# A change to a kernel

A Trainium2 kernel in raw Bass. Each change is traced through the code before it is run; then its result is given, and at the end why.

## The inputs

From the reference program:

~~~python
D_MODEL = 1024
BATCH = 1
SEQ = 256
DEPTH = 1
NORM_EPS = 1e-5
ATT_HEAD_DIM = 128
ATT_HEADS_PER_GROUP = 4
DILATED_GROUPS = ((128, 1), (512, 4), (2048, 16))
N_ATT_GROUPS = len(DILATED_GROUPS)
N_ATT_HEADS = N_ATT_GROUPS * ATT_HEADS_PER_GROUP
ATT_OUT_WIDTH = ATT_HEADS_PER_GROUP * ATT_HEAD_DIM
REL_BUCKETS = 32
REL_MAX_DIST = 2048
RET_HEADS = 4
RET_DK = 128
RET_DV = 256
RET_CHUNK = 128
ROPE_BASE = 10000.0
PROJ_SPLITS = (
    N_ATT_HEADS * ATT_HEAD_DIM, N_ATT_HEADS * ATT_HEAD_DIM, N_ATT_HEADS * ATT_HEAD_DIM,
    RET_HEADS * RET_DK, RET_HEADS * RET_DK,
    RET_HEADS * RET_DV, RET_HEADS * RET_DV,
    D_MODEL, D_MODEL,
)
PROJ_WIDTH = sum(PROJ_SPLITS)
PROJ_OFFSETS = tuple(int(v) for v in np.cumsum(PROJ_SPLITS)[:-1])
N_EXPERTS = 32
TOP_K = 4
D_EXPERT = 1024
SWIGLU_LIMIT = 7.0
SWIGLU_ALPHA = 1.702
MOE_BLOCK = 256
kernel_name = "hybrid_dilated_retention_moe_block"
_drawn_inputs = setup_inputs
def setup_inputs(seed: int = 0) -> dict:
    key = jax.random.key(seed)
    ks = jax.random.split(key, 16)
    D = D_MODEL
    nrm = jax.random.normal
    ret_w = RET_HEADS * RET_DV
    return {
        "x": nrm(ks[0], (BATCH, SEQ, D), jnp.float32),
        "norm_mix_g": 1.0 + 0.02 * nrm(ks[1], (DEPTH, D), jnp.float32),
        "w_in": nrm(ks[2], (DEPTH, D, PROJ_WIDTH), jnp.float32) * D ** -0.5,
        "rel_bias": 0.5 * nrm(ks[3], (REL_BUCKETS, N_ATT_HEADS), jnp.float32),
        "w_att_branch": nrm(ks[4], (DEPTH, ATT_OUT_WIDTH, D), jnp.float32) * ATT_OUT_WIDTH ** -0.5,
        "w_ret_branch": nrm(ks[5], (DEPTH, ret_w, D), jnp.float32) * ret_w ** -0.5,
        "w_out": nrm(ks[6], (DEPTH, D, D), jnp.float32) * D ** -0.5,
        "norm_ffn_g": 1.0 + 0.02 * nrm(ks[7], (DEPTH, D), jnp.float32),
        "w_router": nrm(ks[8], (DEPTH, D, N_EXPERTS), jnp.float32) * D ** -0.5,
        "b_router": 0.01 * nrm(ks[9], (DEPTH, N_EXPERTS), jnp.float32),
        "w1": nrm(ks[10], (DEPTH, N_EXPERTS, D, 2 * D_EXPERT), jnp.float32) * D ** -0.5,
        "b1": 0.01 * nrm(ks[11], (DEPTH, N_EXPERTS, 2 * D_EXPERT), jnp.float32),
        "w2": nrm(ks[12], (DEPTH, N_EXPERTS, D_EXPERT, D), jnp.float32) * D_EXPERT ** -0.5,
        "b2": 0.01 * nrm(ks[13], (DEPTH, N_EXPERTS, D), jnp.float32),
        "norm_final_g": 1.0 + 0.02 * nrm(ks[14], (D,), jnp.float32),
    }
def setup_inputs(seed=0):
    import zlib
    import numpy as np
    out = dict(_drawn_inputs(seed))
    spreads = {}
    factors = {'b1': 8.0, 'b2': 8.0, 'norm_final_g': 2.874}
    for name, (base, spread) in spreads.items():
        noise = np.random.default_rng([zlib.crc32(name.encode()), seed]).standard_normal(out[name].shape)
        drawn = base * np.exp(spread * noise) if base else spread * noise
        out[name] = jnp.asarray(drawn.astype(out[name].dtype))
    for name, factor in factors.items():
        out[name] = (out[name] * factor).astype(out[name].dtype)
    return out
~~~

## The kernel

This version passes the check below. Parts that the changes do not touch are left out, as marked.

~~~python
from contextlib import ExitStack
import numpy as np
import concourse.bass as bass
from concourse import mybir
ALU = mybir.AluOpType
ACT = mybir.ActivationFunctionType
AX = mybir.AxisListType
F32 = mybir.dt.float32
F32R = mybir.dt.float32r
BF16 = mybir.dt.bfloat16
I32 = mybir.dt.int32
U32 = mybir.dt.uint32
P = 128
D = 1024
T = 256
KC = D // P
TT = T // P
EPS = 1e-5
HALF = 512
# ... lines 20 to 28 left out
N_EXP = 32
TOP_K = 4
F = 1024
CAP = 64
FQ = F // P
LIMIT = 7.0
ALPHA = 1.702
MAX_EXTRA = 16
W1_UNITS = 4
# ... lines 38 to 43 stand in the diff
              7680, 8192, 8704, 9216]
N_GROUPS = len(GROUP_COLS)
QK_GROUPS = 8
W_BUFS = 2
UNITS = 4
LAST_UNIT = N_GROUPS * UNITS
def host_constants():
    f = np.float32
    p = np.arange(P)
    t = np.arange(T)
# ... lines 54 to 65 left out
    before = (p[:, None] < p[None, :]).astype(f)
# ... lines 67 to 85 left out
def hybrid_block_kernel(nc, x_in, g_mix, w_in, rel_bias, w_att, w_ret, w_out, g_ffn, w_router, b_router,
                        w1, b1, w2, b2, g_final, c_early, c_lasting, c_decay, c_onehot, c_mask, c_item,
                        c_expert, out):
    with ExitStack() as ctx:
        def sb(name, shape, dt=F32):
            return ctx.enter_context(nc.sbuf_tensor(name, shape, dt))
        def sem(name):
            return ctx.enter_context(nc.semaphore(name))
        ps = ctx.enter_context(nc.psum_tensor("ps", [P, 8, HALF], F32))
        psf = ps[:, :, :].rearrange("p b n -> p (b n)")
        def bank(b, n=1):
            return psf[:, b * HALF:(b + n) * HALF]
        w1_ring = sb("w1_ring", [P, KC, 2 * F])
        w1_ring_end = nc.sbuf_base
        w2_ring = sb("w2_ring", [P, FQ, D])
        w1_flat = w1_ring[:, :, :].rearrange("p k n -> p (k n)")
        w2_flat = w2_ring[:, :, :].rearrange("p k n -> p (k n)")
        win = [w1_flat[:, b * KC * HALF:(b + 1) * KC * HALF].rearrange("p (k n) -> p k n", k=KC)
# ... lines 104 to 115 stand in the diff
        gain = sb("gain", [P, D])
        lasting = sb("lasting", [P, 5 * P])
        before_bf = sb("before_bf", [P, P], BF16)
        ones_bf = sb("ones_bf", [P, P], BF16)
        wr_sb = sb("wr_sb", [P, KC, N_EXP])
# ... lines 121 to 123 left out
        g_col = sb("g_col", [P, KC])
        small = sb("small", [P, 192])
        bias_sb = sb("bias_sb", [P, 2 * F + D], BF16)
# ... lines 127 to 129 left out
        qk = A_QK[:, 0:8192].rearrange("p (g c t) -> p g c t", g=QK_GROUPS, c=4)
        early = A_QK[:, 8192:8192 + 640]
        rot, cosT, sinT = early[:, 0:P], early[:, P:P + T], early[:, P + T:P + 2 * T]
        gateA = A_QK[:, 0:2048].rearrange("p (c t) -> p c t", c=KC)
        gateR = A_QK[:, 2048:4096].rearrange("p (c t) -> p c t", c=KC)
        retT = A_QK[:, 4096:6144].rearrange("p (c t) -> p c t", c=KC)
        watt = A_QK[:, 6144:10240].rearrange("p (c n) -> p c n", c=4)
        vA = A_W[:, 0:3072].rearrange("p (t n) -> p t n", t=TT)
        vR = A_W[:, 3072:5120].rearrange("p (t n) -> p t n", t=TT)
        wout = A_W[:, 0:8192].rearrange("p (k n) -> p k n", k=KC)
        rel_sb = A_W[0:REL_BUCKETS, 7168:7168 + N_ATT_HEADS]
        onehot_sb = A_W[0:REL_BUCKETS, 7200:7584]
        mask_sb = A_W[0:N_ATT_HEADS, 7584:7968]
        tab_sb = w2_flat[0:N_ATT_HEADS, 7168:7552]
        ptb = A_PT[:, 0:2304].rearrange("p (b g q) -> p b g q", b=2, g=GROUPS)
        mergedT = gr[:, :, :].rearrange("p a n -> p (a n)").rearrange("p (c t) -> p c t", c=KC)
        toep = w2_flat[:, 0:3072].rearrange("p (h c) -> p h c", h=N_ATT_HEADS)
        decay = w2_flat[:, 3072:4096].rearrange("p (h i) -> p h i", h=RH)
        probs = w2_flat[:, 4096:6400].rearrange("p (b g k) -> p b g k", b=2, g=GROUPS)
# ... lines 149 to 186 stand in the diff
        negmax = small[:, 8:16]
        denom = small[:, 16:24]
        rden = small[:, 24:32]
        bns = small[:, 32:80].rearrange("p (g s) -> p g s", g=8)
# ... lines 191 to 193 left out
        ssq2 = small[:, 112:116]
# ... lines 195 to 207 left out
        s_win = [[sem(f"w_in_loaded{b}_{half}") for half in range(2)] for b in range(W_BUFS)]
# ... lines 209 to 253 left out
        s_wo = sem("w_out_done")
        s_x2 = sem("residual_ready")
        s_x2sq = sem("residual_squares_summed")
# ... lines 257 to 262 left out
        s_lg = sem("logits_done")
# ... lines 264 to 276 left out
        s_rest = sem("xn_rests_ready")
        s_mid = sem("xn_middle_parts")
        s_rest2 = sem("xn_second_rests_ready")
        s_rest2v = sem("xn_last_second_rest_ready")
        s_lo = sem("xn_low_parts")
# ... lines 282 to 289 stand in the diff
                self.sel2 = sem(f"{name}_second_bias_row_chosen")
                self.slots = sem(f"{name}_slots_ready")
                self.wslots = sem(f"{name}_gated_slots_ready")
# ... lines 293 to 298 left out
                self.ate = sem(f"{name}_act_transposed_stored")
                self.ye = sem(f"{name}_y_stored")
                self.sw = sem(f"{name}_scatter_transposed")
                self.swe = sem(f"{name}_scatter_stored")
                self.chain = sem(f"{name}_vector_steps")
# ... lines 304 to 317 stand in the diff
            return rows_of(view)[:, :, ::-1]
        def by_unit_row(view):
            return view.rearrange("q (u p j) -> q u j p", p=P, j=W1_ROWS)
        def in_unit_rows(view):
            return view.rearrange("q (u j p) -> q u j p", p=P, j=W1_ROWS)
        HALVES = [(t, h, slice(h * HALF, (h + 1) * HALF)) for t in range(TT) for h in range(2)]
# ... lines 324 to 331 left out
        def _(sp):
            for t in range(TT):
                sp.dma_start(xb[:, t, :], x_in[t * P:(t + 1) * P, :]).then_inc(s_x[t], 16)
            sp.dma_start(gain[:, :], bass.AP(g_mix.tensor, 0, [[0, P], [1, D]])).then_inc(s_gain, 16)
            sp.dma_start(lasting[:, :], c_lasting).then_inc(s_last, 16)
            def load_win(g):
                if g >= W_BUFS:
                    sp.wait_ge(s_wl, UNITS * (g - W_BUFS + 1))
                for half in range(2):
                    src = w_in[half * HALF:(half + 1) * HALF, GROUP_COLS[g]:GROUP_COLS[g] + HALF]
                    sp.dma_start(win[g % W_BUFS][:, 4 * half:4 * half + 4, :],
                                 src.rearrange("(k p) n -> p k n", p=P)).then_inc(s_win[g % W_BUFS][half], 16)
            for g in range(17):
# ... lines 345 to 350 left out
                if g == 2:
                    for part in range(3):
                        rows = slice(part * N_EXP, (part + 1) * N_EXP)
                        sp.dma_start(bias_f[rows, 0:2 * F], b1).then_inc(s_bload, 16)
                        sp.dma_start(bias_f[rows, 2 * F:2 * F + D], b2).then_inc(s_bload, 16)
# ... lines 356 to 359 left out
            for half in range(2):
                sp.dma_start(wret[:, 4 * half:4 * half + 4, :],
                             w_ret[half * HALF:(half + 1) * HALF, :].rearrange("(k p) n -> p k n", p=P))\
                    .then_inc(s_wret, 16)
# ... lines 364 to 401 stand in the diff
                with sp.Fori(0, n) as i:
# ... lines 403 to 411 stand in the diff
            sp.wait_ge(s_out, 16 * 2 * TT)
        @block.gpsimd
        def _(pool):
# ... lines 415 to 420 left out
            for c in range(3):
                cols = slice(c * D, (c + 1) * D)
                if c:
                    pool.wait_ge(s_bias, 4 * c)
                pool.tensor_copy(bias[:, cols], bias_f[:, cols]).then_inc(s_bias, 1)
                for part in (1, 2):
                    rows = slice(part * N_EXP, (part + 1) * N_EXP)
# ... lines 428 to 431 left out
                    pool.tensor_copy(bias[rows, cols], bias_f[rows, cols]).then_inc(s_bias, 1)
                rows = slice(2 * N_EXP, 3 * N_EXP)
# ... lines 434 to 437 left out
                pool.tensor_copy(bias[rows, cols], bias_f[rows, cols]).then_inc(s_bias, 1)
            pool.wait_ge(s_bias, 12)
            pool.wait_ge(s_gain, 32)
            def gain_residual(t):
                for h in range(2):
                    pool.wait_ge(s_x2, 2 * t + h + 1)
                    cols = slice(h * HALF, (h + 1) * HALF)
                    pool.tensor_tensor(in_unit_rows(xg[:, t, cols]), in_unit_rows(x2[:, t, cols]),
                                       by_unit_row(gain[:, cols]), ALU.mult).then_inc(s_xg, 1)
            def second_rest(n, t, h):
                cols = slice(h * HALF, (h + 1) * HALF)
                pool.wait_ge(s_mid, n + 1)
                pool.tensor_tensor(rest[:, t, cols], rest[:, t, cols], xs[:, 1, t, cols], ALU.subtract)\
                    .then_inc(s_rest2, 1)
            gain_residual(0)
            gain_residual(1)
# ... lines 454 to 459 stand in the diff
        def _(act):
            def store_projection(g):
                b = 2 * (g % 2)
                act.wait_ge(s_wu, UNITS * (g + 1))
                if g < GROUPS:
                    act.activation(turned(A_QK[:, g * 1024:(g + 1) * 1024]), rows_of(bank(b, 2)), ACT.Copy)\
                        .then_inc(s_proje, 1)
                elif g < 8:
                    act.activation(A_QK[:, g * 1024:(g + 1) * 1024], bank(b, 2), ACT.Copy).then_inc(s_proje, 1)
                elif g < 11:
                    act.activation(vA[:, :, (g - 8) * HALF:(g - 7) * HALF], ps[:, b:b + 2, :], ACT.Copy).then_inc(s_proje, 1)
                elif g < 13:
                    act.activation(vR[:, :, (g - 11) * HALF:(g - 10) * HALF], ps[:, b:b + 2, :], ACT.Copy).then_inc(s_proje, 1)
                elif g < 15:
                    act.activation(gr[:, :, (g - 13) * HALF:(g - 12) * HALF], ps[:, b:b + 2, :], ACT.Silu).then_inc(s_proje, 1)
# ... lines 475 to 477 left out
            def high(u):
                raw, hi, _ = unit_views(u)
# ... lines 480 to 488 left out
            for t in range(TT):
# ... lines 490 to 492 left out
                act.activation(gr[:, 0, :], xb[:, t, :], ACT.Square, accum_out=ssq[:, t:t + 1]).then_inc(s_sq, 1)
# ... lines 494 to 500 left out
            act.dma_start(gain[:, :], bass.AP(g_ffn.tensor, 0, [[0, P], [1, D]])).then_inc(s_gain, 16)
            store_and_split(0)
            act.dma_start(decay, c_decay.rearrange("p (h i) -> p h i", h=RH)).then_inc(s_decay, 16)
            act.dma_start(wr_sb[:, :, :].rearrange("p (u j) e -> p u j e", j=W1_ROWS),
                          w_router.rearrange("(u p j) e -> p u j e", p=P, j=W1_ROWS)).then_inc(s_small, 16)
            act.dma_start(br_sb[:, :], bass.AP(b_router.tensor, 0, [[0, P], [1, N_EXP]])).then_inc(s_small, 16)
            act.dma_start(item_sb[:, :], c_item).then_inc(s_small, 16)
            act.dma_start(expert_sb[:, :], c_expert).then_inc(s_small, 16)
            with nc.allow_non_contiguous_dma(reason="1024 words, off the critical path"):
                act.dma_start(g_col[:, :].rearrange("p (u j) -> p u j", j=W1_ROWS),
                              g_ffn.rearrange("(u p j) -> p u j", p=P, j=W1_ROWS)).then_inc(s_small, 16)
# ... lines 512 to 516 left out
            act.dma_start(toep, bass.AP(scratch.tensor, 0, [[1, P], [384, N_ATT_HEADS], [1, T]])).then_inc(s_toep, 16)
            for g in range(3, 5):
                store_and_split(g)
            def exps(s):
                act.wait_ge(s_max, s + 1)
                act.activation(probs[:, s % 2, :, 0:P], probs[:, s % 2, :, 0:P], ACT.Exp,
                               bias=negmax[:, 2 * s:2 * s + 1], accum_out=denom[:, 2 * s:2 * s + 1]).then_inc(s_exp, 1)
                act.activation(probs[:, s % 2, :, P:384], probs[:, s % 2, :, P:384], ACT.Exp,
                               bias=negmax[:, 2 * s + 1:2 * s + 2],
                               accum_out=denom[:, 2 * s + 1:2 * s + 2]).then_inc(s_exp, 1)
            def store_pt(s):
                for g in range(GROUPS):
# ... lines 529 to 531 left out
                    act.activation(ptb[:, s % 2, g, :], ps[:, 4 + g, 0:384], ACT.Copy).then_inc(s_pte, 1)
# ... lines 533 to 554 left out
            def high_out(k):
                raw, hi, _ = wout_views(k)
# ... lines 557 to 565 left out
            for k in range(UNITS, KC):
                high_out(k)
            def square(n):
                t, h, cols = HALVES[n]
# ... lines 570 to 576 stand in the diff
                act.wait_ge(s_xg, n + 1)
                act.wait_ge(s_r2, t + 1)
                act.activation(xs[:, 0, t, cols], xg[:, t, cols], ACT.Copy, scale=rstd[:, t:t + 1]).then_inc(s_hi, 1)
            def middle_part(n):
                t, h, cols = HALVES[n]
                act.wait_ge(s_rest, n + 1)
                act.activation(xs[:, 1, t, cols], rest[:, t, cols], ACT.Copy).then_inc(s_mid, 1)
            def low_part(n):
                t, h, cols = HALVES[n]
                act.wait_ge(*((s_rest2, n + 1) if n < 3 else (s_rest2v, 1)))
                act.activation(xs[:, 2, t, cols], rest[:, t, cols], ACT.Copy).then_inc(s_lo, 1)
            def root(t):
                act.wait_ge(s_ms2, t + 1)
                act.activation(rstd[:, t:t + 1], rstd[:, t:t + 1], ACT.Sqrt, scale=1.0 / D).then_inc(s_root2, 1)
# ... lines 591 to 612 left out
            for t in range(TT):
                act.activation(by_unit_row(bank(4 + 2 * t, 2)), in_unit_rows(x2[:, t, :]), ACT.Copy).then_inc(s_res, 1)
            act.wait_ge(s_tk, 1)
            for t in range(TT):
                act.activation(gexp[:, t, :], top[:, 8 * t:8 * t + 4], ACT.Exp, bias=lowest[:, t, :],
                               accum_out=gden[:, t:t + 1]).then_inc(s_tke, 1)
            act.wait_ge(s_xg, 2 * TT)
            act.dma_start(gain[:, :], bass.AP(g_final.tensor, 0, [[0, P], [1, D]])).then_inc(s_gain, 16)
            def store_x(s, i):
                act.wait_ge(s.gathered, i + 1)
                act.activation(XT.rearrange("p k s -> p (k s)"), bank(2), ACT.Copy).then_inc(s.x, 1)
            def sigmoid(s, i):
                act.wait_ge(s.g, i + 1)
                act.activation(sg, gl, ACT.Sigmoid, scale=ALPHA).then_inc(s.sig, 1)
            def store_act(s, i):
                act.wait_ge(s.at, i + 1)
                act.activation(actT, bank(2), ACT.Copy).then_inc(s.ate, 1)
# ... lines 630 to 652 left out
            for t in range(TT):
                act.wait_ge(*((s_scattered, N_EXP + 1) if t else (s_first, 1)))
                act.activation(junk, bank(4 + 2 * t, 2), ACT.Square, accum_out=ssum[:, t:t + 1]).then_inc(s_lsq, 1)
# ... lines 656 to 659 left out
        def _(pe):
# ... lines 661 to 670 left out
            def project(g):
# ... lines 672 to 674 left out
                for u in range(UNITS):
# ... lines 676 to 679 left out
                    for kk in range(2):
                        k = 2 * u + kk
                        first, last = k == 0, k == KC - 1
# ... lines 683 to 763 left out
            pe.matmul(ps[0:N_ATT_HEADS, 7, 0:384], rel_sb, onehot_sb, start=True, stop=True).then_inc(s_tabp, 1)
# ... lines 765 to 818 left out
            def transpose_x2(t):
                for h in range(2):
                    pe.wait_ge(s_x2, 2 * t + h + 1)
# ... lines 822 to 825 left out
            def logits(t):
# ... lines 827 to 830 left out
                mm.then_inc(s_lg, 1)
# ... lines 832 to 837 left out
            for t in range(TT):
# ... lines 839 to 845 left out
                mm.then_inc(s_wo, 1)
            pe.wait_ge(s_wr, KC)
# ... lines 848 to 852 left out
            pe.matmul(ps[:, 3, 0:32], before_bf[:, :], mask_bf[:, 0, :], start=True, stop=True)
            pe.matmul(ps[:, 3, 32:64], before_bf[:, :], mask_bf[:, 1, :], start=True, stop=False)
            pe.matmul(ps[:, 3, 32:64], ones_bf[:, :], mask_bf[:, 0, :], start=False, stop=True)
            pe.matmul(ps[:, 3, 64:96], ones_bf[:, :], mask_bf[:, 0, :], start=True, stop=False)
            pe.matmul(ps[:, 3, 64:96], ones_bf[:, :], mask_bf[:, 1, :], start=False, stop=True).then_inc(s_pos, 1)
            def gather(s, i):
                pe.wait_ge(s.slots, i + 1)
                for k in range(KC):
                    for part in range(3):
                        for t in range(TT):
# ... lines 863 to 884 stand in the diff
                    mm = pe.transpose(ps[:, 2, j * P:(j + 1) * P], act_sb[:, j * P:(j + 1) * P], ident)
                mm.then_inc(s.at, 1)
            def transpose_slots(s, i):
                pe.wait_ge(s.wslots, i + 1)
                for t in range(TT):
                    mm = pe.transpose(ps[:, 2, t * P:(t + 1) * P], s_w[:, t, :], ident)
                mm.then_inc(s.sw, 1)
            def down_bias(s, i):
                pe.wait_ge(s.sel2, i + 1)
                pe.wait_ge(s.ate, i + 1)
# ... lines 895 to 926 stand in the diff
                    mm = pe.matmul(bank(4 + 2 * t + c), sc_w[rows, t * P:(t + 1) * P], y_sb[rows, :], start=False,
                                   stop=True, skip_group_check=True)
                return mm
            def scatter(s, i):
                pe.wait_ge(s.ye, i + 1)
                pe.wait_ge(s.swe, i + 1)
                for t in range(TT):
                    mm = scatter_tile(t)
                mm.then_inc(s_scattered, 1)
            def scatter_last(s, i):
                pe.wait_ge(s.ye, i + 1)
                pe.wait_ge(s.swe, i + 1)
                scatter_tile(0).then_inc(s_first, 1)
                scatter_tile(1).then_inc(s_scattered, 1)
# ... lines 941 to 976 stand in the diff
            chain = [0]
            def link(ins):
                chain[0] += 1
                ins.then_inc(s_dve, 1)
                dve.wait_ge(s_dve, chain[0])
            def root_mean_square():
                dve.wait_ge(s_sq, TT)
                dve.tensor_scalar(rstd, ssq, 1.0 / D, EPS, ALU.mult, ALU.add).then_inc(s_ms, 1)
# ... lines 985 to 1006 left out
            dve.tensor_tensor(tab_sb, ps[0:N_ATT_HEADS, 7, 0:384], mask_sb, ALU.add).then_inc(s_tabd, 1)
# ... lines 1008 to 1048 left out
            def store_att(s):
                dve.wait_ge(s_pv, s + 1)
                dve.tensor_copy(turned(attT[:, s, :]), rows_of(ps[:, 7, 0:T])).then_inc(s_pve, 1)
# ... lines 1052 to 1061 left out
            for h in range(RH):
                dve.wait_ge(s_rs, h + 1)
                dve.tensor_tensor(st[:, h, 0:T], ps[:, 4 + h, 0:T], decay[:, h, :], ALU.mult)
                dve.tensor_tensor(st[:, h, T:384], ps[:, 4 + h, T:384], decay[:, h, 0:P], ALU.mult).then_inc(s_rse, 1)
# ... lines 1066 to 1084 left out
            for t in range(TT):
# ... lines 1086 to 1090 left out
                for h in range(RH):
                    n = 4 * t + h
                    last = dve.scalar_tensor_tensor(gr[:, t, h * DV:(h + 1) * DV], ret_head(t, h), mv[:, n, 0:1],
# ... lines 1094 to 1123 left out
            def residual(t):
                dve.wait_ge(s_x[t], 32)
                dve.wait_ge(s_wo, t + 1)
                for h in range(2):
                    cols = slice(h * HALF, (h + 1) * HALF)
                    dve.tensor_tensor(in_unit_rows(x2[:, t, cols]), by_unit_row(xb[:, t, cols]),
                                      by_unit_row(bank(4 + 2 * t + h)), ALU.add).then_inc(s_x2, 1)
            def residual_scale(t):
                dve.wait_ge(s_x2sq, 2 * t + 2)
# ... lines 1133 to 1137 left out
            def first_rest(n):
                t, h, cols = HALVES[n]
# ... lines 1140 to 1155 left out
            for t in range(TT):
                dve.wait_ge(s_lg, t + 1)
                last = dve.scalar_tensor_tensor(lg[t], ps[:, t, 0:N_EXP], rstd[:, t:t + 1],
# ... lines 1159 to 1169 left out
            dve.tensor_reduce(mask_bf[:, :, :], chosen.rearrange("p t j e -> p t e j"), AX.X, ALU.max).then_inc(s_mask, 1)
            dve.tensor_reduce(mask_f, chosen.rearrange("p t j e -> p t e j"), AX.X, ALU.max).then_inc(s_maskf, 1)
# ... lines 1172 to 1213 left out
            link(dve.tensor_scalar(lists[0:1, 64:80], lists[0:1, 64:80], float(P - 1), None, ALU.min))
            dve.tensor_copy(list_i[0:1, 16:32], lists[0:1, 64:80])
            for b in range(1, 4):
                last = dve.tensor_scalar(lists[0:1, 80:96] if b == 1 else lists[0:1, 96 + 16 * (b - 2):112 + 16 * (b - 2)],
                                         lists[0:1, 64:80], float(b * N_EXP), -float(N_EXP), ALU.is_ge, ALU.mult)
            link(last)
            for b in range(3):
                link(dve.tensor_tensor(lists[0:1, 64:80], lists[0:1, 64:80], lists[0:1, 80 + 16 * b:96 + 16 * b], ALU.add))
            dve.tensor_copy(list_i[0:1, 32:48], lists[0:1, 64:80]).then_inc(s_table, 1)
            dve.wait_ge(s_table, 1)
            def gated_slots(s, i, col):
                for t in range(TT):
                    last = dve.tensor_scalar(s_w[:, t, :], slot_ids, posm[:, t, bass.ds(col, 1)],
                                             gates[:, t, bass.ds(col, 1)], ALU.is_equal, ALU.mult)
                last.then_inc(s.wslots, 1)
# ... lines 1229 to 1236 stand in the diff
                dve.wait_ge(s.g, i + 1)
                dve.scalar_tensor_tensor(ul, ul, 1.0, gl, ALU.add, ALU.mult).then_inc(s.chain, 1)
                dve.wait_ge(s.chain, i * 2 + 2)
                dve.wait_ge(s.sig, i + 1)
                dve.tensor_tensor(act_sb.rearrange("s (j p) -> s j p", j=W2_ROWS),
# ... lines 1242 to 1248 stand in the diff
                dve.tensor_copy(sc_w, ps[:, 2, 0:T]).then_inc(s.swe, 1)
            dve.wait_ge(s_res, TT)
            choose_bias(sel1, main.sel1, 0)
# ... lines 1252 to 1277 stand in the diff
                dve.wait_ge(s_scattered, N_EXP + 1)
                dve.wait_ge(main.sel1, N_EXP)
                dve.wait_ge(main.sel2, N_EXP)
                with dve.Fori(0, n) as i:
                    item = dve.value_load(list_i[0:1, bass.ds(i + 16, 1)], min_val=0, max_val=P - 1)
                    choose_bias(sel1, extra.sel1, item)
# ... lines 1284 to 1291 stand in the diff
            dve.wait_ge(s_gain, 48)
            for n, (t, h, cols) in enumerate(HALVES):
                if h == 0:
                    dve.wait_ge(s_lroot, t + 1)
                    link(dve.reciprocal(ssum[:, t:t + 1], ssum[:, t:t + 1]))
                dve.scalar_tensor_tensor(xb[:, t, cols], bank(4 + 2 * t + h), ssum[:, t:t + 1], gain[:, cols],
                                         ALU.mult, ALU.mult).then_inc(s_fin, 1)
_INS = ["x", "norm_mix_g", "w_in", "rel_bias", "w_att_branch", "w_ret_branch", "w_out", "norm_ffn_g",
        "w_router", "b_router", "w1", "b1", "w2", "b2", "norm_final_g"]
# ... lines 1301 to 1321 left out
~~~

## The check

Each version is built for the chip and then run in the instruction-level simulator with its race detector on. The run must end, and the outputs must be finite and agree with the reference within bounds. A version can fail by a data race, a semaphore race, a deadlock, NaN or inf, wrong values, a read of memory that it has not written, or a refusal by the build. The simulator fills memory that was never written with NaN and refuses most reads of bytes that still belong to an earlier tile. The race detector takes semaphore waits and drains, with what follows from them, as order. Queue order serves between TensorE's matmuls and transposes, except in the row-tile case below; on another engine it does not order a compute instruction's write after an earlier compute instruction's read, whatever the distance. It also counts as data races, when nothing orders them, two engines on one PSUM bank and 32-partition quadrant, reads included; two matmuls from different row tiles of one tiling mode into one bank and quadrant; and two Pool instructions in which different Q7 cores both read or both write the same 16 partitions, the cores being counted from each operand's start partition. A wait on an engine's compute instruction covers its earlier compute instructions. Most reads of SBUF or PSUM bytes last written under another tensor's name are refused, padding included.

## Change 1, to the kernel above

~~~diff
--- before.py
+++ after.py
@@ -38,6 +38,11 @@
 W1_ROWS = KC // W1_UNITS
 W2_UNITS = 2
 W2_ROWS = FQ // W2_UNITS
+E_UNITS = W1_UNITS + W2_UNITS
+UNIT_WORDS = W1_ROWS * 2 * F
+RING = 9
+TRIPLE = 3
+N_UNITS = N_EXP * E_UNITS
 BIAS_ROWS = 3 * N_EXP
 GROUP_COLS = [0, 512, 1024, 1536, 2048, 2560, 4608, 5120,
               3072, 3584, 4096, 5632, 6144, 6656, 7168,
@@ -104,12 +109,15 @@
                for b in range(W_BUFS)]
         w_parts = nc.alloc_sbuf_tensor_at("w_parts", [P, UNITS, 2, 2, HALF], F32R, offset=w1_ring_end - 4 * UNITS * 4 * HALF)
         xb = sb("xb", [P, TT, D])
+        behind_xb = nc.alloc_sbuf_tensor_at("behind_xb", [P, UNIT_WORDS], F32, offset=nc.sbuf_base - 4 * TT * D)
         hT_lo = nc.alloc_sbuf_tensor_at("hT_lo", [P, KC, T], F32R, offset=nc.sbuf_base - 4 * TT * D)
         A_QK = sb("A_QK", [P, 8192 + 2048])
         mergedT_lo = nc.alloc_sbuf_tensor_at("mergedT_lo", [P, KC, T], F32R, offset=nc.sbuf_base - 4 * 10240)
+        behind_gates = nc.alloc_sbuf_tensor_at("behind_gates", [P, UNIT_WORDS], F32, offset=nc.sbuf_base - 4 * 10240 + 4 * 2048)
         A_W = sb("A_W", [P, 8192])
         hT_hi = nc.alloc_sbuf_tensor_at("hT_hi", [P, KC, T], F32R, offset=nc.sbuf_base - 4 * 8192 + 4 * 5120)
         A_PT = sb("A_PT", [P, 2304])
+        behind_merged = nc.alloc_sbuf_tensor_at("behind_merged", [P, UNIT_WORDS], F32, offset=nc.sbuf_base - 4 * 2304)
         mergedT_hi = nc.alloc_sbuf_tensor_at("mergedT_hi", [P, KC, T], F32R, offset=nc.sbuf_base - 4 * 2304)
         gr = sb("gr", [P, TT, D])
         attT = sb("attT", [P, SLOTS, T])
@@ -149,38 +157,39 @@
         st = w2_flat[:, 6400:7936].rearrange("p (h i) -> p h i", h=RH)
         rtmp = w2_flat[:, 4096:5120]
         wret = w2_flat.rearrange("p (k n) -> p k n", k=KC)
-        chosen = A_QK[:, 0:TT * TOP_K * N_EXP].rearrange("p (t j e) -> p t j e", t=TT, j=TOP_K)
-        weighed = A_QK[:, 512:512 + TT * TOP_K * N_EXP].rearrange("p (t j e) -> p t j e", t=TT, j=TOP_K)
-        mask_f = A_QK[:, 1024:1088].rearrange("p (t e) -> p t e", t=TT)
         xT = A_QK[:, 2048:4096].rearrange("p (t k q) -> p t k q", t=TT, k=KC)
-        xs = A_QK[:, 4096:7168].bitcast(BF16).rearrange("p (s t d) -> p s t d", s=3, t=TT)
-        junk = A_QK[:, 7168:8192]
+        squares = A_QK[:, 4096:4096 + HALF]
+        xs = A_QK[:, 6144:9216].bitcast(BF16).rearrange("p (s t d) -> p s t d", s=3, t=TT)
+        junk = A_QK[:, 9216:10240]
         xg = A_W[:, 0:2048].rearrange("p (t d) -> p t d", t=TT)
         rest = A_W[:, 2048:4096].rearrange("p (t d) -> p t d", t=TT)
         x2 = A_W[:, 6144:8192].rearrange("p (t d) -> p t d", t=TT)
-        posm = A_QK[:, 8192:8448].rearrange("p (t c) -> p t c", t=TT)
-        gates = A_QK[:, 8448:8704].rearrange("p (t c) -> p t c", t=TT)
-        top = A_QK[:, 8704:8960]
+        chosen = A_W[:, 4096:4096 + TT * TOP_K * N_EXP].rearrange("p (t j e) -> p t j e", t=TT, j=TOP_K)
+        weighed = A_W[:, 4352:4352 + TT * TOP_K * N_EXP].rearrange("p (t j e) -> p t j e", t=TT, j=TOP_K)
+        posm = A_W[:, 4608:4864].rearrange("p (t c) -> p t c", t=TT)
+        gates = A_W[:, 4864:5120].rearrange("p (t c) -> p t c", t=TT)
+        top = A_W[:, 5120:5376]
+        s_w = A_W[:, 5376:5632].rearrange("p (t s) -> p t s", t=TT)
+        s_one = A_W[:, 5632:5696].bitcast(BF16).rearrange("p (t s) -> p t s", t=TT)
+        mask_f = A_W[:, 5696:5760].rearrange("p (t e) -> p t e", t=TT)
+        lists = A_W[0:1, 5760:5888]
+        list_i = lists.bitcast(I32)
         ids = top[:, 16:32].rearrange("p (t j) -> p t j", t=TT)
         gexp = top[:, 96:104].rearrange("p (t j) -> p t j", t=TT)
         gden = top[:, 104:106]
         lowest = top[:, 106:108].rearrange("p (t j) -> p t j", t=TT)
         sel1 = A_W[:, 0:CAP // 2].bitcast(BF16)
         sel2 = A_W[:, CAP // 2:CAP].bitcast(BF16)
-        XT = A_W[:, 2048:2560].rearrange("p (k s) -> p k s", k=KC)
-        gl = A_W[:, 2560:3072]
-        ul = A_W[:, 3072:3584]
-        sg = A_W[:, 3584:4096]
-        act_sb = A_W[:, 4096:4608]
-        actT = A_W[:, 4608:5120]
-        y_sb = A_W[:, 5120:5632]
-        sc_w = A_W[:, 5632:5632 + T]
-        s_w = A_QK[:, 9216:9472].rearrange("p (t s) -> p t s", t=TT)
-        s_one = A_QK[:, 9472:9536].bitcast(BF16).rearrange("p (t s) -> p t s", t=TT)
+        sc_w = A_W[:, 256:256 + T]
+        XT = A_W[:, 512:1024].rearrange("p (k s) -> p k s", k=KC)
+        gl = A_W[:, 1024:1536]
+        ul = A_W[:, 1536:2048]
+        sg = A_W[:, 2048:2560]
+        act_sb = A_W[:, 2560:3072]
+        actT = A_W[:, 3072:3584]
+        y_sb = A_W[:, 3584:4096]
         bias = bias_sb[0:BIAS_ROWS, :]
         bias_f = w2_flat[0:BIAS_ROWS, 4096:7168]
-        lists = A_QK[0:1, 9600:9728]
-        list_i = lists.bitcast(I32)
         mask_bf = sb("mask_bf", [P, TT, N_EXP], BF16)
         scratch = nc.dram_tensor("bias_scratch", (N_ATT_HEADS, 384), F32, kind="Internal").ap()
         ssq, rstd = small[:, 0:2], small[:, 2:4]
@@ -282,8 +291,6 @@
         s_bf = sem("bf16_tables_ready")
         class Steps:
             def __init__(self, name):
-                self.w1 = [sem(f"{name}_w1_loaded{u}") for u in range(W1_UNITS)]
-                self.w2 = [sem(f"{name}_w2_loaded{u}") for u in range(W2_UNITS)]
                 self.w1_used = sem(f"{name}_w1_used")
                 self.w2_used = sem(f"{name}_w2_used")
                 self.sel1 = sem(f"{name}_first_bias_row_chosen")
@@ -304,14 +311,38 @@
         main, extra = Steps("main"), Steps("extra")
         s_w2tail = [sem(f"last_w2_rows_loaded{j}") for j in range(W2_ROWS)]
         s_first = sem("first_tile_scattered")
-        def load_w1(sp, s, e, u):
+        s_unit = [sem(f"ring_unit_loaded{j}") for j in range(RING)]
+        s_used = sem("ring_units_used")
+        s_extra1 = [sem(f"extra_w1_loaded{u}") for u in range(W1_UNITS)]
+        s_extra2 = [sem(f"extra_w2_loaded{u}") for u in range(W2_UNITS)]
+        def w1_part(n):
+            return w1_flat[:, n * UNIT_WORDS:(n + 1) * UNIT_WORDS]
+        def w2_part(n):
+            return w2_flat[:, n * UNIT_WORDS:(n + 1) * UNIT_WORDS]
+        ring = [w1_part(1), w1_part(0), w2_part(0), w2_part(1), w1_part(2), w1_part(3),
+                behind_merged[:, :], behind_xb[:, :], behind_gates[:, :]]
+        def w1_tile(flat):
+            return flat.rearrange("p (j n) -> p j n", j=W1_ROWS)
+        def w2_tile(flat):
+            return flat.rearrange("p (j n) -> p j n", j=W2_ROWS)
+        def w1_source(e, u):
             rows = W1_ROWS * P
-            src = w1[bass.ds(e, 1), u * rows:(u + 1) * rows, :].rearrange("e (p j) n -> p (e j) n", j=W1_ROWS)
-            sp.dma_start(w1_ring[:, u * W1_ROWS:(u + 1) * W1_ROWS, :], src).then_inc(s.w1[u], 16)
-        def load_w2(sp, s, e, u):
+            return w1[bass.ds(e, 1), u * rows:(u + 1) * rows, :].rearrange("e (p j) n -> p (e j) n", j=W1_ROWS)
+        def w2_source(e, u):
             rows = W2_ROWS * P
-            src = w2[bass.ds(e, 1), u * rows:(u + 1) * rows, :].rearrange("e (p j) n -> p (e j) n", j=W2_ROWS)
-            sp.dma_start(w2_ring[:, u * W2_ROWS:(u + 1) * W2_ROWS, :], src).then_inc(s.w2[u], 16)
+            return w2[bass.ds(e, 1), u * rows:(u + 1) * rows, :].rearrange("e (p j) n -> p (e j) n", j=W2_ROWS)
+        def w1_number(e, u):
+            return u if e == 0 else W1_UNITS + E_UNITS * (e - 1) + u
+        def w2_number(e, u):
+            return W1_UNITS + E_UNITS * e + W1_UNITS + u if e < N_EXP - 1 else N_UNITS - W2_UNITS + u
+        def place(n):
+            return ring[n % RING], s_unit[n % RING], 16 * (n // RING + 1)
+        def load_w1(sp, e, u, n):
+            flat, landed, _ = place(n)
+            sp.dma_start(w1_tile(flat), w1_source(e, u)).then_inc(landed, 16)
+        def load_w2(sp, e, u, n):
+            flat, landed, _ = place(n)
+            sp.dma_start(w2_tile(flat), w2_source(e, u)).then_inc(landed, 16)
         def rows_of(view):
             return view.rearrange("p (b q) -> p b q", q=P)
         def turned(view):
@@ -364,38 +395,60 @@
             load_win(18)
             sp.dma_start(wout[:, 0:5, :], w_out[0:5 * P, :].rearrange("(k p) n -> p k n", p=P)).then_inc(s_wouta, 16)
             sp.wait_ge(s_wl, UNITS * 18)
-            load_w1(sp, main, 0, 1)
+            load_w1(sp, 0, 0, 0)
             sp.wait_ge(s_wl, LAST_UNIT)
-            load_w1(sp, main, 0, 0)
+            load_w1(sp, 0, 1, 1)
             sp.wait_ge(s_wu, LAST_UNIT)
             for t in range(TT):
                 sp.dma_start(xb[:, t, :], x_in[t * P:(t + 1) * P, :]).then_inc(s_x[t], 16)
             sp.dma_start(wout[:, 5:8, :], w_out[5 * P:D, :].rearrange("(k p) n -> p k n", p=P)).then_inc(s_woutb, 16)
             sp.wait_ge(s_br, 4)
+            load_w1(sp, 0, 2, 2)
+            load_w1(sp, 0, 3, 3)
+            sp.wait_ge(s_wo, TT)
+            for u in range(3):
+                load_w1(sp, 1, u, 4 + u)
+            sp.wait_ge(s_x2, 2 * TT)
+            load_w1(sp, 1, 3, 7)
+            sp.wait_ge(s_x2sq, 2 * TT)
+            sp.wait_ge(s_lg, TT)
+            load_w2(sp, 0, 0, 8)
+            sp.wait_ge(s_used, 1)
+            load_w2(sp, 0, 1, 9)
+            for i in range(1, TRIPLE):
+                for u in range(W1_UNITS):
+                    n = w1_number(i + 1, u)
+                    sp.wait_ge(s_used, n - RING + 1)
+                    load_w1(sp, i + 1, u, n)
+                for u in range(W2_UNITS):
+                    n = w2_number(i, u)
+                    sp.wait_ge(s_used, n - RING + 1)
+                    load_w2(sp, i, u, n)
+            with sp.Fori(1, (N_EXP - 2) // TRIPLE) as r:
+                for i in range(TRIPLE):
+                    for u in range(W1_UNITS):
+                        n = w1_number(i + 1, u)
+                        sp.wait_ge(s_used, r * (TRIPLE * E_UNITS) + n - RING + 1)
+                        load_w1(sp, r * TRIPLE + i + 1, u, n)
+                    for u in range(W2_UNITS):
+                        n = w2_number(i, u)
+                        sp.wait_ge(s_used, r * (TRIPLE * E_UNITS) + n - RING + 1)
+                        load_w2(sp, r * TRIPLE + i, u, n)
+            for u in range(W1_UNITS):
+                n = w1_number(N_EXP - 1, u)
+                sp.wait_ge(s_used, n - RING + 1)
+                load_w1(sp, N_EXP - 1, u, n)
             for u in range(W2_UNITS):
-                load_w2(sp, main, 0, u)
-            sp.wait_ge(s_wo, TT)
-            for u in range(2, W1_UNITS):
-                load_w1(sp, main, 0, u)
-            for u in range(W1_UNITS):
-                sp.wait_ge(main.w1_used, u + 1)
-                load_w1(sp, main, 1, u)
-            with sp.Fori(1, N_EXP - 1) as e:
-                for u in range(W1_UNITS):
-                    sp.wait_ge(main.w1_used, e * W1_UNITS + u + 1)
-                    load_w1(sp, main, e + 1, u)
-                for u in range(W2_UNITS):
-                    sp.wait_ge(main.w2_used, e * W2_UNITS - (W2_UNITS - 1 - u))
-                    load_w2(sp, main, e, u)
-            sp.wait_ge(main.w2_used, (N_EXP - 2) * W2_UNITS + 1)
-            load_w2(sp, main, N_EXP - 1, 0)
-            sp.wait_ge(main.w2_used, (N_EXP - 2) * W2_UNITS + 2)
+                n = w2_number(N_EXP - 2, u)
+                sp.wait_ge(s_used, n - RING + 1)
+                load_w2(sp, N_EXP - 2, u, n)
+            sp.wait_ge(s_used, N_UNITS - 2 - RING + 1)
+            load_w2(sp, N_EXP - 1, 0, N_UNITS - 2)
+            sp.wait_ge(s_used, N_UNITS - 1 - RING + 1)
             for j in range(W2_ROWS):
-                rows = W2_ROWS * P
-                src = w2[N_EXP - 1:N_EXP, rows:2 * rows, :].rearrange("e (p j) n -> p (e j) n", j=W2_ROWS)
-                sp.dma_start(w2_ring[:, W2_ROWS + j, :], src[:, j, :]).then_inc(s_w2tail[j], 16)
-            sp.wait_ge(main.w1_used, N_EXP * W1_UNITS)
-            sp.wait_ge(main.w2_used, N_EXP * W2_UNITS)
+                flat, _, _ = place(N_UNITS - 1)
+                sp.dma_start(w2_tile(flat)[:, j, :], w2_source(N_EXP - 1, 1)[:, j, :]).then_inc(s_w2tail[j], 16)
+            sp.wait_ge(s_used, N_UNITS)
             sp.wait_ge(s_table, 1)
             n = sp.value_load(list_i[0:1, 0:1], min_val=0, max_val=MAX_EXTRA)
             with sp.If(n > 0):
@@ -403,9 +456,9 @@
                     sp.wait_ge(s_scattered, i + N_EXP + 1)
                     e = sp.value_load(list_i[0:1, bass.ds(i + 32, 1)], min_val=0, max_val=N_EXP - 1)
                     for u in range(W1_UNITS):
-                        load_w1(sp, extra, e, u)
+                        sp.dma_start(w1_tile(w1_part(u)), w1_source(e, u)).then_inc(s_extra1[u], 16)
                     for u in range(W2_UNITS):
-                        load_w2(sp, extra, e, u)
+                        sp.dma_start(w2_tile(w2_part(u)), w2_source(e, u)).then_inc(s_extra2[u], 16)
             for n, (t, h, cols) in enumerate(HALVES):
                 sp.wait_ge(s_fin, n + 1)
                 sp.dma_start(out[t * P:(t + 1) * P, cols], xb[:, t, cols]).then_inc(s_out, 16)
@@ -454,6 +507,7 @@
             second_rest(0, 0, 0)
             second_rest(1, 0, 1)
             second_rest(2, 1, 0)
+            pool.wait_ge(s_lo, 2 * TT)
             pool.memset(sc_w, 0.0).then_inc(main.swe, 1)
             pool.memset(y_sb, 0.0).then_inc(main.ye, 1)
         @block.scalar
@@ -570,7 +624,7 @@
                 act.wait_ge(s_x2, n + 1)
                 if n:
                     act.wait_ge(s_x2sq, n)
-                act.activation(junk[:, 0:HALF], x2[:, t, cols], ACT.Square, accum_out=ssq2[:, n:n + 1])\
+                act.activation(squares, x2[:, t, cols], ACT.Square, accum_out=ssq2[:, n:n + 1])\
                     .then_inc(s_x2sq, 1)
             def high_part(n):
                 t, h, cols = HALVES[n]
@@ -863,22 +917,35 @@
                             mm = pe.matmul(ps[:, 2, k * CAP:(k + 1) * CAP], xs[:, part, t, k * P:(k + 1) * P],
                                            s_one[:, t, :], start=(part == 0 and t == 0), stop=(part == 2 and t == 1))
                 mm.then_inc(s.gathered, 1)
-            def hidden(s, i):
-                pe.wait_ge(s.x, i + 1)
-                for k in range(KC):
-                    if k % W1_ROWS == 0:
-                        pe.wait_ge(s.w1[k // W1_ROWS], i * 16 + 16)
+            def hidden_unit(flat, u):
+                tile = w1_tile(flat)
+                for j in range(W1_ROWS):
+                    k = u * W1_ROWS + j
                     for c in range(4):
                         o = ps[CAP * (c % 2):CAP * (c % 2) + CAP, c // 2, :]
-                        mm = pe.matmul(o, XT[:, k, :], w1_ring[:, k, c * HALF:(c + 1) * HALF],
+                        mm = pe.matmul(o, XT[:, k, :], tile[:, j, c * HALF:(c + 1) * HALF],
                                        start=(k == 0), stop=(k == KC - 1))
-                    if k % W1_ROWS == W1_ROWS - 1:
-                        mm.then_inc(s.w1_used, 1)
-                    if k == W1_ROWS - 1:
-                        pe.wait_ge(s.sel1, i + 1)
-                        for c in range(4):
-                            o = ps[CAP * (c % 2):CAP * (c % 2) + CAP, c // 2, :]
-                            pe.matmul(o, sel1[0:BIAS_ROWS, :], bias[:, c * HALF:(c + 1) * HALF], start=False, stop=False)
+                return mm
+            def hidden_bias(s, i):
+                pe.wait_ge(s.sel1, i + 1)
+                for c in range(4):
+                    o = ps[CAP * (c % 2):CAP * (c % 2) + CAP, c // 2, :]
+                    pe.matmul(o, sel1[0:BIAS_ROWS, :], bias[:, c * HALF:(c + 1) * HALF], start=False, stop=False)
+            def hidden(i, first, rounds=0):
+                pe.wait_ge(main.x, i + 1)
+                for u in range(W1_UNITS):
+                    flat, landed, count = place(first + u)
+                    pe.wait_ge(landed, rounds + count)
+                    hidden_unit(flat, u).then_inc(s_used, 1)
+                    if u == 0:
+                        hidden_bias(main, i)
+            def hidden_extra(i):
+                pe.wait_ge(extra.x, i + 1)
+                for u in range(W1_UNITS):
+                    pe.wait_ge(s_extra1[u], i * 16 + 16)
+                    hidden_unit(w1_part(u), u).then_inc(extra.w1_used, 1)
+                    if u == 0:
+                        hidden_bias(extra, i)
             def transpose_act(s, i):
                 pe.wait_ge(s.act, i + 1)
                 for j in range(4):
@@ -895,32 +962,43 @@
                 for c in range(2):
                     pe.matmul(ps[CAP * c:CAP * c + CAP, 3, :], sel2[0:BIAS_ROWS, :],
                               bias[:, 2 * F + c * HALF:2 * F + (c + 1) * HALF], start=True, stop=False)
-            def down_row(q):
+            def down_row(flat, q):
                 for c in range(2):
                     lhs = actT[:, (q % 4) * P + (q // 4) * CAP:(q % 4) * P + (q // 4) * CAP + CAP]
-                    mm = pe.matmul(ps[CAP * c:CAP * c + CAP, 3, :], lhs, w2_ring[:, q, c * HALF:(c + 1) * HALF],
+                    mm = pe.matmul(ps[CAP * c:CAP * c + CAP, 3, :], lhs,
+                                   w2_tile(flat)[:, q % W2_ROWS, c * HALF:(c + 1) * HALF],
                                    start=False, stop=(q == FQ - 1))
                 return mm
-            def project_down(s, i):
-                down_bias(s, i)
+            def down_unit(flat, u):
+                for q in range(u * W2_ROWS, (u + 1) * W2_ROWS):
+                    mm = down_row(flat, q)
+                return mm
+            def project_down(i, first, rounds=0):
+                down_bias(main, i)
                 for u in range(W2_UNITS):
-                    pe.wait_ge(s.w2[u], i * 16 + 16)
-                    for q in range(u * W2_ROWS, (u + 1) * W2_ROWS):
-                        mm = down_row(q)
-                    mm.then_inc(s.w2_used, 1)
+                    flat, landed, count = place(first + u)
+                    pe.wait_ge(landed, rounds + count)
+                    down_unit(flat, u).then_inc(s_used, 1)
                     if u == 0:
-                        transpose_slots(s, i)
-            def project_down_last(s, i):
-                down_bias(s, i)
-                pe.wait_ge(s.w2[0], i * 16 + 16)
-                for q in range(W2_ROWS):
-                    mm = down_row(q)
-                mm.then_inc(s.w2_used, 1)
-                transpose_slots(s, i)
+                        transpose_slots(main, i)
+            def project_down_last(i):
+                down_bias(main, i)
+                flat, landed, count = place(w2_number(i, 0))
+                pe.wait_ge(landed, count)
+                down_unit(flat, 0).then_inc(s_used, 1)
+                transpose_slots(main, i)
+                flat, _, _ = place(w2_number(i, 1))
                 for j in range(W2_ROWS):
                     pe.wait_ge(s_w2tail[j], 16)
-                    mm = down_row(W2_ROWS + j)
-                mm.then_inc(s.w2_used, 1)
+                    mm = down_row(flat, W2_ROWS + j)
+                mm.then_inc(s_used, 1)
+            def project_down_extra(i):
+                down_bias(extra, i)
+                for u in range(W2_UNITS):
+                    pe.wait_ge(s_extra2[u], i * 16 + 16)
+                    down_unit(w2_part(u), u).then_inc(extra.w2_used, 1)
+                    if u == 0:
+                        transpose_slots(extra, i)
             def scatter_tile(t):
                 for c in range(2):
                     rows = slice(CAP * c, CAP * c + CAP)
@@ -941,36 +1019,39 @@
             pe.wait_ge(s_lo, 2 * TT)
             gather(main, 0)
             pe.wait_ge(s_bias, 12)
-            hidden(main, 0)
+            hidden(0, w1_number(0, 0))
             gather(main, 1)
             pe.wait_ge(main.x, 2)
             transpose_act(main, 0)
             pe.wait_ge(s_res, TT)
-            with pe.Fori(0, N_EXP - 2) as i:
-                hidden(main, i + 1)
-                pe.wait_ge(main.ate, i + 1)
-                gather(main, i + 2)
-                scatter(main, i)
-                pe.wait_ge(main.x, i + 3)
-                project_down(main, i)
-                pe.wait_ge(main.swe, i + 2)
-                transpose_act(main, i + 1)
-            hidden(main, N_EXP - 1)
+            with pe.Fori(0, (N_EXP - 2) // TRIPLE) as r:
+                rounds = r * (16 * TRIPLE * E_UNITS // RING)
+                for k in range(TRIPLE):
+                    i = r * TRIPLE + k
+                    hidden(i + 1, w1_number(k + 1, 0), rounds)
+                    pe.wait_ge(main.ate, i + 1)
+                    gather(main, i + 2)
+                    scatter(main, i)
+                    pe.wait_ge(main.x, i + 3)
+                    project_down(i, w2_number(k, 0), rounds)
+                    pe.wait_ge(main.swe, i + 2)
+                    transpose_act(main, i + 1)
+            hidden(N_EXP - 1, w1_number(N_EXP - 1, 0))
             scatter(main, N_EXP - 2)
-            project_down(main, N_EXP - 2)
+            project_down(N_EXP - 2, w2_number(N_EXP - 2, 0))
             pe.wait_ge(main.swe, N_EXP)
             transpose_act(main, N_EXP - 1)
             scatter(main, N_EXP - 1)
-            project_down_last(main, N_EXP - 1)
+            project_down_last(N_EXP - 1)
             scatter_last(main, N_EXP)
             pe.wait_ge(s_table, 1)
             n = pe.value_load(list_i[0:1, 0:1], min_val=0, max_val=MAX_EXTRA)
             with pe.If(n > 0):
                 with pe.Fori(0, n) as i:
                     gather(extra, i)
-                    hidden(extra, i)
+                    hidden_extra(i)
                     transpose_act(extra, i)
-                    project_down(extra, i)
+                    project_down_extra(i)
                     scatter(extra, i)
         @block.vector
         def _(dve):
@@ -1229,8 +1310,11 @@
             def choose_bias(tile, done, col):
                 dve.tensor_scalar(tile[0:BIAS_ROWS, :], lasting[0:BIAS_ROWS, 2 * P:2 * P + CAP],
                                   own[0:BIAS_ROWS, bass.ds(col, 1)], None, ALU.mult).then_inc(done, 1)
+            def hidden_done(i):
+                dve.wait_ge(s_used, i * E_UNITS + 2 * W1_UNITS - E_UNITS)
+            def down_done(i):
+                dve.wait_ge(s_used, i * E_UNITS + W1_UNITS + E_UNITS)
             def activate(s, i):
-                dve.wait_ge(s.w1_used, i * W1_UNITS + W1_UNITS)
                 dve.tensor_scalar(gl, bank(0), LIMIT, None, ALU.min).then_inc(s.g, 1)
                 dve.tensor_scalar(ul, bank(1), LIMIT, -LIMIT, ALU.min, ALU.max).then_inc(s.chain, 1)
                 dve.wait_ge(s.chain, i * 2 + 1)
@@ -1242,7 +1326,6 @@
                                   ul.rearrange("s (p j) -> s j p", j=W2_ROWS),
                                   sg.rearrange("s (p j) -> s j p", j=W2_ROWS), ALU.mult).then_inc(s.act, 1)
             def store_y(s, i):
-                dve.wait_ge(s.w2_used, i * W2_UNITS + W2_UNITS)
                 dve.tensor_copy(y_sb, bank(3)).then_inc(s.ye, 1)
             def store_scatter(s, i):
                 dve.wait_ge(s.sw, i + 1)
@@ -1252,26 +1335,32 @@
             choose_bias(sel2, main.sel2, 0)
             dve.wait_ge(main.gathered, 1)
             slots(main, 1, 1)
+            dve.wait_ge(s_used, W1_UNITS)
             activate(main, 0)
             choose_bias(sel1, main.sel1, 1)
             dve.wait_ge(main.gathered, 2)
             slots(main, 2, 2)
             with dve.Fori(0, N_EXP - 2) as i:
                 gated_slots(main, i, i)
+                hidden_done(i + 1)
                 activate(main, i + 1)
                 choose_bias(sel1, main.sel1, i + 2)
                 dve.wait_ge(main.gathered, i + 3)
                 slots(main, i + 3, i + 3)
                 store_scatter(main, i)
+                down_done(i)
                 store_y(main, i)
                 choose_bias(sel2, main.sel2, i + 1)
             gated_slots(main, N_EXP - 2, N_EXP - 2)
+            hidden_done(N_EXP - 1)
             activate(main, N_EXP - 1)
             store_scatter(main, N_EXP - 2)
+            down_done(N_EXP - 2)
             store_y(main, N_EXP - 2)
             choose_bias(sel2, main.sel2, N_EXP - 1)
             gated_slots(main, N_EXP - 1, N_EXP - 1)
             store_scatter(main, N_EXP - 1)
+            dve.wait_ge(s_used, N_UNITS)
             store_y(main, N_EXP - 1)
             n = dve.value_load(list_i[0:1, 0:1], min_val=0, max_val=MAX_EXTRA)
             with dve.If(n > 0):
@@ -1284,8 +1373,10 @@
                     choose_bias(sel2, extra.sel2, item)
                     slots(extra, i, item)
                     gated_slots(extra, i, item)
+                    dve.wait_ge(extra.w1_used, i * W1_UNITS + W1_UNITS)
                     activate(extra, i)
                     store_scatter(extra, i)
+                    dve.wait_ge(extra.w2_used, i * W2_UNITS + W2_UNITS)
                     store_y(extra, i)
                 dve.wait_ge(s_scattered, n + N_EXP + 1)
                 dve.memset(lists[0:1, 64:65], 0.0)
~~~

### Trace

1. Hunk list.
 - Constants: E_UNITS 6, UNIT_WORDS 4096, RING 9, TRIPLE 3, N_UNITS 192.
 - Three overlays of 16 KiB: `behind_xb`, `behind_gates`, `behind_merged`.
 - Views: router tables move from A_QK to A_W 4096..5888; `xs` to A_QK 6144..9216; `junk` to 9216..10240; new `squares` at A_QK 4096..4608; expert work tiles move down to A_W 256..4096.
 - Semaphores: 12 per-phase load semaphores go; `s_unit[9]`, `s_used`, `s_extra1[4]`, `s_extra2[2]` come.
 - Ring helpers, SP load schedule, extra loads.
 - Pool: a wait on `s_lo` before the memsets. ACT: `square` writes `squares`.
 - PE: `hidden`, `project_down` and their last and extra forms; the main loop is unrolled by three.
 - DVE: waits move out of `activate` and `store_y` onto `s_used`.

2. Does the numbering agree on both queues? `w1_number`: expert 0 gives 0..3, expert 1 gives 4..7, expert 2 gives 10..13, expert 31 gives 184..187. `w2_number`: expert 0 gives 8,9; expert 1 14,15; expert 30 188,189; expert 31 190,191. PE consumes hidden(0), hidden(1), down(0), hidden(2), down(1), ..., hidden(31), down(30), down(31): exactly 0..191 in order, one `s_used` increment each.

3. SP loads. The prologue issues 0..7, 8, 9, then i=1: 10..13, 14, 15; i=2: 16..19, 20, 21. Fori r=1, i=0 loads expert 4 with n=4+u; its true number is 22+u, and 22 % 9 = 4, the same position. Its wait is 18+4-8=14, so unit 13 is used and slot 4 is free. At r=9, i=2: experts 30 (w1) and 29 (w2), units 178..183. Then 184..191 are explicit. The wait for 191 is 183, which frees unit 182; 182 % 9 = 2 and 191 % 9 = 2.

4. PE landing counts. `rounds = r * 32`. At r=0, k=0, unit 4 waits for 16. At r=0, k=1, unit 10 waits on slot 1 for 32. At k=2, units 18,19 wait on slots 0,1 for 48. At r=1, k=0, unit 22 is the third load of slot 4, 48 = 32+16. At r=9, k=2, w1 unit 16+162=178: 178//9+1=20, 320 = 288+32. After the loop 184 waits for 336, its 21st load. All agree.

5. Can two loads share a slot semaphore in flight? The DMA skill page warns that intermediate counts of overlapping DMAs mislead. Load n+9 waits for unit n to be used, and PE used it only after the full count, so a slot never has two in flight. Unit 191 uses `s_w2tail` instead, one semaphore per row, and PE waits for 16 on each.

6. Deadlock? Load n needs only unit n-9, an earlier consumption, and PE needs units in order. SP stops at `s_x2`, `s_x2sq`, `s_lg` before unit 8. Those depend on xb, wout and router data issued earlier by SP or ACT; nothing later on SP feeds them. Unit 9 waits for `s_used` 1, which unit 0, loaded already, supplies. No cycle.

7. Early slots. ring[0] is `w1_part(1)`, loaded at `s_wl` 72, the bytes the passing code loaded there; ring[1] is `w1_part(0)` at LAST_UNIT; ring[2], ring[3] are the w2 halves after `s_br` 4; ring[4], ring[5] cover the `w_parts` bytes (last 8192 words of w1_ring) after `s_wo` 2. Every `w_parts` reader in the output projection is finished by then.

8. `behind_merged` starts at A_PT: 16384 bytes against 9216 + 8192 in A_PT and `gr`, so attT is untouched. It is loaded after `s_wo` 2. `mergedT_hi` is read by PE before that; the split reads of `mergedT` feed those matmuls. No printed later line reads gr or ptb.

9. `behind_xb` is xb plus A_QK 0..2048. The load waits for `s_x2` 4, the last reads of xb in `residual`; DVE had waited `s_wo`, so `mergedT_lo` is read too. The old `chosen`, `weighed`, `mask_f` were here and have moved. At the end DVE writes xb after `s_used` 192, then SP stores it: those bytes are rewritten under the name xb before the read.

10. `behind_gates` is A_QK 2048..6144: xT and `squares`. SP waits `s_x2sq` 4 (ACT squares done) and `s_lg` 2 (PE finished reading xT). `xs` begins at 6144, past its end. Nothing else with a printed view lies inside.

11. `xs` and `squares` against earlier contents. watt (6144..10240) and retT (4096..6144) are read by the branch matmuls. ACT `square` waits `s_x2`, DVE's residual waits `s_wo`, and a PE wait covers earlier PE work. `high_part` waits `s_xg`, which hangs on `s_x2`. Ordered. `xs` is 6144 bf16 = 3072 words; `junk` starts right after it, so the last Square does not touch it.

12. Moved router tables at A_W 4096..5888 lie on wout rows 4 and 5. Their printed writers follow the logits on DVE, after `s_wo`. Sizes: chosen 256, weighed 256, posm 256, gates 256, top 256, s_w 256, s_one 64 (128 bf16), mask_f 64, lists 128; the ends meet at 5888 and x2 starts at 6144. Any early fill of posm or lists would sit in lines 415-420, 1094-1123 or 1172-1213, which are left out.

13. Work tiles now overlie xg (0..2048) and rest (2048..4096). sc_w 256..512 and y_sb 3584..4096: Pool memsets wait `s_lo` 4; low parts follow second rests, middle parts, first rests and high parts, so every reader of xg and rest is behind. XT (512..1024): ACT `store_x` waits `gathered`, and PE gathered after `s_lo` 4. gl, ul, act_sb: DVE writes after `s_used` 4, which follows the same gather. sg and actT follow gl and `at`. sel1, sel2 keep their addresses, and `s_res` guards them as before.
 Does the new Pool wait deadlock? Low parts 0..2 need `s_rest2` from Pool, issued above the wait; the fourth uses DVE. No.

14. DVE counts. `hidden_done(i)` = 6i+2: hidden(1) ends at 8, hidden(31) at 188. `down_done(i)` = 6i+10: down(0) ends at 10, down(30) at 190. Last wait 192. At loop i=0 `hidden_done(1)` covers the bias matmuls too, since they precede units 5..7 in PE order. `store_y(i)` overwrites y_sb after `scatter(i)`, which precedes `project_down(i)` on PE.

15. Extra path: SP waits `s_used` 192 before reusing w1_ring and w2_ring; loads use `s_extra1/2` at 16 per trip, and the next trip waits `s_scattered`. DVE waits `extra.w1_used` 4i+4 and `extra.w2_used` 2i+2, both incremented.

16. Legality. `w1_tile` gives [128,2,2048], `w2_tile` [128,4,1024]; F32 operands in SBUF from partition 0, the outputs on the same banks and partitions as before. Semaphores grow by 16-12=4; the total cannot be formed. No SBUF growth, since the overlays reuse existing bytes.

17. Weighing. No printed line gives a fault. The riskiest access is the load into `behind_gates` over xT and `squares`, closed by `sp.wait_ge(s_lg, TT)` with `sp.wait_ge(s_x2sq, 2 * TT)`; next is the memset of `sc_w` on xg, closed by `pool.wait_ge(s_lo, 2 * TT)`. What remains is an unseen early writer of a moved table or an unseen user of `junk`. The forecast is that the version passes.

Verdict before the run: it passes the check (chance of passing: 83 in 100).

### Result

The version passed the check. It also gave the right result on a Trainium2 chip.

## Why change 1 passed

A near version failed with a data race:

~~~text
RaceCondition: Single-core race (core 0)
WRITE(A_W) without proper synchronization with prior op READ(A_W) which is Activation instruction #165, but this WRITE is only synchronized with Activation instructions through #164.
Prior Instruction I-919 : ACT Activation wait:S[xn_rests_ready]>=4 out=[dt.bfloat16@A_QK_set+15872:[[20480, 128], [1, 512]]] in=[dt.float32@A_W_set+3584:[[8192, 128], [1, 512]], 0, 1, 0] func=ActivationFunctionType.Copy  update:S[xn_middle_parts]++1
Current Instruction I-504 :  PL Memset out=[dt.float32@A_W_set+3584:[[8192, 128], [1, 512]]] mode=Const constant=0  update:S[main_y_stored]++1
~~~

From that version to this one:

~~~diff
--- before.py
+++ after.py
@@ -508,4 +508,5 @@
             second_rest(1, 0, 1)
             second_rest(2, 1, 0)
+            pool.wait_ge(s_lo, 2 * TT)
             pool.memset(sc_w, 0.0).then_inc(main.swe, 1)
             pool.memset(y_sb, 0.0).then_inc(main.ye, 1)
~~~

The place that could break is `pool.memset(y_sb, 0.0)`. The change moves `y_sb` from A_W 5120..5632 to `A_W[:, 3584:4096]`, the last 512 words of `rest`: tile 1, half 1, HALVES entry 3.

Pool's other waits stop short of that half. `second_rest` runs on Pool for n = 0, 1, 2 only and waits `s_mid` up to 3; the fourth second rest signals through `s_rest2v`, as `low_part` shows. Without a further wait, Pool has seen three middle parts while `middle_part(3)` may still be reading.

The near version shows exactly this pair. I-919 waits `xn_rests_ready` >= 4 and reads A_W at 3584; I-504 memsets A_W at 3584 and increments `main_y_stored`. Pool was synchronized through Activation #164, and the reader is #165.

`pool.wait_ge(s_lo, 2 * TT)` makes Pool wait for four low parts. `low_part(3)` stands after `middle_part(3)` in the data chain and reads the same half. By the check's rule, a wait on an engine's compute instruction covers its earlier compute instructions, so both reads are ordered before the memset. The same wait stands before `pool.memset(sc_w, 0.0)`, which now lies on `xg`; the message names no race there.

The trace in hindsight. The forecast was right. Step 13 decided it: the memsets of `sc_w` and `y_sb` wait for `s_lo` 4, behind the readers of `xg` and `rest`, and the new wait makes no cycle. Step 17 names the `sc_w` memset as second riskiest, while the near run shows the `y_sb` one on `rest`; step 13 covers both.

One sentence of step 10 is false: `gateR` (A_QK 2048..4096), `retT` (4096..6144) and a part of `qk` are printed views that lie inside `behind_gates`. The check reports no race on those bytes, so the forecast is not affected. Step 12 speaks of writers on DVE only, but `gexp` and `gden`, which lie in `top`, are written by ACT, after its wait on `s_tk`. The ring numbers recount: 30/3 = 10 rounds, 32 per round, 320 for unit 178, 336 for unit 184.

Steps 7, 8, 11, 12 and 13 rest partly on left-out lines. The pass settles the doubts about unseen early writers of moved tables and unseen users of `junk` as far as the check goes. The reported chip run, not the simulator pass, speaks for the chip.

To carry over. When a change moves a buffer onto bytes that another engine reads in several pieces, check that the first writer's waits reach the last piece, above all where one piece's step runs on another engine and signals another semaphore.
